# A change to a kernel

A Trainium2 kernel in Tile for eight cores. Each change is traced through the code before it is run; then its result is given, and at the end why.

## The inputs

From the reference program:

~~~python
D_MODEL = 1024
BATCH = 1
SEQ = 1024
DEPTH = 1
CONV_WIDTH = D_MODEL // 2
RWKV_WIDTH = D_MODEL - CONV_WIDTH
RWKV_HEAD = 64
RWKV_HEADS = RWKV_WIDTH // RWKV_HEAD
CONV_K = 31
DECAY_LORA = 64
A_LORA = 64
GATE_LORA = 160
D_FF = 2816
FFN_CONV_K = 3
N_RWKV_IN = 3 * RWKV_WIDTH + DECAY_LORA + A_LORA + GATE_LORA
N_IN = 2 * CONV_WIDTH + N_RWKV_IN
RWKV_SPLITS = (RWKV_WIDTH, 2 * RWKV_WIDTH, 3 * RWKV_WIDTH,
               3 * RWKV_WIDTH + DECAY_LORA, 3 * RWKV_WIDTH + DECAY_LORA + A_LORA)
RMS_EPS = 1e-6
LN_EPS = 1e-5
LNX_EPS = 64e-5
kernel_name = 'hymba_conformer_rwkv7_convffn_adaln'
~~~

The reference program's inputs, by name, type and shape, before any split over the cores:

~~~text
x: bfloat16 [1, 1024, 1024]
c: bfloat16 [1, 1024]
ada_w: bfloat16 [1, 1024, 6144]
ada_b: bfloat16 [1, 6144]
mix_pre_g: bfloat16 [1, 1024]
mix_post_g: bfloat16 [1, 1024]
w_in: bfloat16 [1, 1024, 2848]
conv_dw_w: bfloat16 [1, 31, 512]
conv_dw_b: bfloat16 [1, 512]
conv_ln_g: bfloat16 [1, 512]
conv_ln_b: bfloat16 [1, 512]
rwkv_mu: bfloat16 [1, 1824]
w0: bfloat16 [1, 512]
w2: bfloat16 [1, 64, 512]
a0: bfloat16 [1, 512]
a2: bfloat16 [1, 64, 512]
g2: bfloat16 [1, 160, 512]
k_k: bfloat16 [1, 512]
k_a: bfloat16 [1, 512]
r_k: bfloat16 [1, 8, 64]
lnx_g: bfloat16 [1, 512]
lnx_b: bfloat16 [1, 512]
w_out: bfloat16 [1, 1024, 1024]
ffn_pre_g: bfloat16 [1, 1024]
ffn_post_g: bfloat16 [1, 1024]
w_up: bfloat16 [1, 1024, 5632]
ffn_dw_w: bfloat16 [1, 3, 5632]
ffn_dw_b: bfloat16 [1, 5632]
w_down: bfloat16 [1, 2816, 1024]
~~~

## The kernel

This version passes the check below. Parts that the changes do not touch are left out, as marked.

~~~python
import numpy as np
import ml_dtypes
import concourse.tile as tile
import concourse.bass as bass
from concourse import mybir
from concourse.libnrt import PhysicalAddress
from concourse.replica_groups import get_dma_mask_from_physical, logical_to_physical_core_id
BF = mybir.dt.bfloat16
F32 = mybir.dt.float32
AF = mybir.ActivationFunctionType
OP = mybir.AluOpType
A8 = ("core_a", "core_b", "hbm")
GROUP = [list(range(8))]
NT = 22
HALF = 11
LOG2 = 0.6931471805599453
def input_shard_spec():
    return {"ada_w": (None, A8, None), "c": (None, A8)}
def _consts():
    p = np.arange(128)
    s = p % 64
    t = np.arange(64)
    ident = np.eye(128)
    bones = (p[:, None] // 64 == p[None, :] // 64).astype(np.float64)
# ... lines 25 to 33 left out
    ones = np.ones((128, 128))
    return np.concatenate([ident, bones, g1, g2, md, mo, ist, ones], axis=1).astype(ml_dtypes.bfloat16)
def kernel(tc, ins, outs):
    nc = tc.nc
    out = outs[0]
    V, S, G, T = nc.vector, nc.scalar, nc.gpsimd, nc.tensor
    NOSYNC = mybir.DependencyInfo(mybir.DependencyClass.NoSync, mybir.DependencyReason.DATA)
    after = {}
    class Ordered:
        def __init__(self, eng, key):
            self.eng, self.key = eng, key
        def __getattr__(self, name):
            f = getattr(self.eng, name)
            def call(*a, **kw):
                r = f(*a, **kw)
                if self.key in after:
                    tc.add_manual_dep(r.ins, after[self.key].ins.name, NOSYNC, reason="order")
                return r
            return call
    V, T, S = Ordered(V, "V"), Ordered(T, "T"), Ordered(S, "S")
    SYNC = mybir.DependencyInfo(mybir.DependencyClass.Sync, mybir.DependencyReason.DATA)
    const_np = _consts()
    const_d = nc.inline_tensor(const_np, name="kconst")
    flag_d = nc.inline_tensor(np.tile(np.array([[0, 1, 1, 1, 1, 1, 1, 1]], np.float32), (128, 1)), name="kflag")
    S.preload_act_table_set("natural_log_exp_and_others")
    big = tc.sbuf_pool(name="big", bufs=1)
    psp = tc.psum_pool(name="psp", bufs=1)
    big_p = big.__enter__()
    ps_p = psp.__enter__()
    PSB = {"A": 2, "Y": 2, "U": 1, "B": 3}
    def PS(shape=(128, 512), dt=F32, tag="A"):
        return ps_p.tile(list(shape), dt, tag=tag, bufs=PSB[tag], name="ps_" + tag)
    def mm(o, l, r, start=True, stop=True, **kw):
        return T.matmul(o, lhsT=l, rhs=r, start=start, stop=stop, **kw)
    def bc(ap, n):
        return ap.unsqueeze(2).broadcast_to([ap.shape[0], ap.shape[1], n])
    cst = big_p.tile([128, const_np.shape[1]], BF, name="cst")
    ident = cst[:, 0:128]
    bones = cst[:, 128:256]
# ... lines 73 to 77 left out
    ones = cst[:, 704:832]
    colA = big_p.tile([128, 128], F32, name="colA")
    colE = big_p.tile([128, 64], F32, name="colE")
    colC = big_p.tile([128, 136], F32, name="colC")
    colD = big_p.tile([128, 64], F32, name="colD")
    xT = big_p.tile([128, 8, 128], BF, name="xT")
    modR = big_p.tile([128, 32], F32, name="modR")
    wout = big_p.tile([128, 8, 1024], BF, tag="wout", name="wout")
    uyT = big_p.tile([128, 8, 128], BF, name="uyT")
    win = big_p.tile([128, 8, 2848], BF, tag="regA", name="win")
    ada_r = big_p.tile([128, 8, 2, 512], BF, tag="regB", name="ada_r")
    diag = big_p.tile([128, 4, 31, 128], BF, tag="regC", name="diag")
# ... lines 90 to 93 left out
    def t1k(shape=(128, 512), dt=BF):
        cnt[0] += 1
        return w.tile(list(shape), dt, tag="t1k", bufs=7, name=f"t1k_{cnt[0]}")
    def t2k(shape=(128, 512), dt=F32):
        cnt[0] += 1
        return w.tile(list(shape), dt, tag="t2k", bufs=6, name=f"t2k_{cnt[0]}")
# ... lines 100 to 102 left out
    ccol = w.tile([128, 1], BF, name="ccol")
# ... lines 104 to 110 left out
    flagt = w.tile([128, 8], F32, name="flagt")
    nc.scalar.dma_start(out=flagt[:], in_=flag_d[:, :])
    rA = w.tile([128, 128], BF, name="rA")
    rE = w.tile([64, 128], BF, name="rE")
    rB = w.tile([128, 128], BF, name="rB")
    rC = w.tile([128, 128], BF, name="rC")
    rD = w.tile([64, 128], BF, name="rD")
# ... lines 118 to 120 left out
    def rows(ap):
        return ap.rearrange("(r c) -> r c", c=128)
    small = []
    rowpos = {}
    def load_rows(t, tl, pos, name, n, src):
        rowpos[name] = (t, pos)
        small.append((tl[pos:pos + n, :], src))
        return pos + n
# ... lines 129 to 133 left out
    w2a2 = w.tile([128, 512], BF, name="w2a2")
    w0a0 = w.tile([1, 2, 512], BF, name="w0a0")
# ... lines 136 to 147 left out
    g2a = w.tile([128, 512], BF, name="g2a")
    g2b = w.tile([32, 512], BF, name="g2b")
# ... lines 150 to 155 left out
    small.append((rD[48:56, :], rows(ins["ffn_post_g"][0])))
    def cA(name, i=0):
        return cAr(name, 1, i)
    def cAr(name, n, i=0):
        t, q = rowpos[name]
        return (colA if t == "A" else colE)[:, q + i:q + i + n]
    def do_small(n):
        for _ in range(n):
            if small:
                o, i = small.pop(0)
                nc.sync.dma_start(out=o, in_=i)
    wv = ins["w_in"][0].rearrange("(k p) n -> p k n", p=128)
    bulk = []
    def crit():
        return tc.high_priority(offset=4000)
    def bulk_dma(o, i, depth=3):
        d = nc.sync.dma_start(out=o, in_=i)
        if len(bulk) >= depth:
            tc.add_manual_dep(d.ins, bulk[-depth].ins.name, SYNC, reason="pace")
        if bulk:
            tc.add_manual_dep(d.ins, bulk[-1].ins.name, NOSYNC, reason="order")
        bulk.append(d)
        return d
    RW = 1024
# ... lines 180 to 195 left out
    def load_up(t0, n, tag, hold=None, a0=0, a1=99, tl=None):
        if tl is None:
            tl = big_p.tile([128, 8, 2, n * 128], BF, tag=tag, name=f"wup{t0}")
        for a in range(a0, min(a1, n), 2):
            b = min(a + 2, n)
            for gv in range(2):
                base = gv * 2816 + t0 * 128
                d = bulk_dma(tl[:, :, gv, a * 128:b * 128], wuv[:, :, base + a * 128:base + b * 128])
                if hold is not None and a == a0:
                    tc.add_manual_dep(d.ins, hold.ins.name, SYNC, reason="hold")
        for i in range(n):
            wup[t0 + i] = (tl, i)
        return tl
    ev1 = w.tile([128, 8, 16], F32, name="ev1")
    ev2 = w.tile([128, 8, 32], F32, name="ev2")
    mnR = w.tile([128, 8, 128], BF, name="mnR")
    stR = w.tile([128, 8, 64], BF, name="stR")
    cctx = tc.collective(replica_groups=GROUP, shared_outs=[ev1[:], ev2[:], mnR[:], stR[:]], sems=4)
    cc = cctx.__enter__()
    epsc = w.tile([128, 4], F32, name="epsc")
# ... lines 216 to 219 left out
    mhalf = w.tile([128, 1], F32, name="mhalf")
    V.memset(mhalf[:], -0.5)
    eps6 = big_p.tile([128, 1], F32, name="eps6")
    V.memset(eps6[:], 1e-6)
    def sigmoid_steps(dst, src, tmp, post_bias=None):
        S.activation(tmp, src, AF.Exp, scale=-1.0)
        S.activation(tmp, tmp, AF.Ln, bias=1.0)
        if post_bias is None:
            return S.activation(dst, tmp, AF.Exp, scale=-1.0)
        return S.activation(dst, tmp, AF.Exp, scale=-1.0, bias=post_bias)
    cf = w.tile([128, 4], F32, name="cf")
    V.tensor_scalar(cf[:, 0:1], ccol[:], -40.0, None, OP.max)
    sigmoid_steps(cf[:, 1:2], cf[:, 0:1], cf[:, 2:3])
    csb = w.tile([128, 1], BF, name="csb")
# ... lines 234 to 237 left out
    mine1 = w.tile([128, 16], F32, name="mine1")
    V.tensor_copy(mine1[:], pm[:])
    cc.remote_dma_broadcast_einops(ev1[:], mine1[:], remote_sem=cc.sems[0], repeat="R p f -> S p R f")
    cc.wait_inc(cc.sems[0], 16, acquire=[ev1[:]])
    def cols(dst, src, n, on_act=False):
        pt = PS((128, 128), BF)
        T.transpose(pt[:, 0:n], src[0:n, :], ident[0:n, 0:n])
        if on_act:
            S.activation(dst[:, 0:n], pt[:, 0:n], AF.Copy)
        else:
            V.tensor_copy(dst[:, 0:n], pt[:, 0:n])
    def keep_warm(src, n):
        pw_ = PS()
        for _ in range(n):
            mm(pw_[:], ones, src)
# ... lines 253 to 255 left out
    ss = w.tile([128, 4], F32, name="ss")
    rst = w.tile([128, 4], F32, name="rst")
    flag = w.tile([128, 1], F32, name="flag")
# ... lines 259 to 277 left out
    colB = w.tile([128, 128], BF, name="colB")
    cols(colB, rB, 124, True)
    keep_warm(xn[:, 0:512], 3)
    modM = w.tile([128, 16], F32, name="modM")
    s1 = w.tile([128, 8], F32, name="s1")
    shf = w.tile([128, 8], F32, name="shf")
    hT = w.tile([128, 8, 160], BF, name="hT")
    hh = t1k((128, 8, 32))
    with crit():
        V.tensor_reduce(modM[:], ev1[:].rearrange("p r f -> p f r"), mybir.AxisListType.X, OP.add)
        V.tensor_tensor(modM[:], modM[:], cAr("ada_b", 16), OP.add)
        V.scalar_tensor_tensor(s1[:], modM[:, 8:16], 1.0, cAr("mix_pre_g", 8), OP.add, OP.mult)
        for k in range(8):
            if k % 2:
                S.activation(hT[:, k, 32:160], ptn[k % 2][:, k // 2, :], AF.Identity, scale=s1[:, k:k + 1], bias=modM[:, k:k + 1])
            else:
                V.tensor_scalar(hT[:, k, 32:160], ptn[k % 2][:, k // 2, :], s1[:, k:k + 1], modM[:, k:k + 1], OP.mult, OP.add)
        V.tensor_scalar(shf[:], modM[:, 0:8], flag[:], None, OP.mult)
        V.tensor_tensor(hh[:], pth[:], bc(s1[:], 32), OP.mult)
        V.tensor_tensor(hT[:, :, 0:32], hh[:], bc(shf[:], 32), OP.add)
    omu = w.tile([128, 15], F32, name="omu")
    V.tensor_scalar(omu[:], cAr("mu", 15), -1.0, 1.0, OP.mult, OP.add)
    def mkdiag(j):
        for a, b in ((0, 16), (16, 31)):
            G.tensor_tensor(diag[:, j, a:b, :], ident.unsqueeze(1).broadcast_to([128, b - a, 128]),
                            bc(colB[:, 0:124].rearrange("p (k j) -> p k j", j=4)[:, a:b, j], 128), OP.mult)
    for j in range(3):
        mkdiag(j)
    def proj(po, c0, m):
        for k in range(8):
            mm(po, win[:, k, c0:c0 + m], hT[:, k, :], start=(k == 0), stop=(k == 7))
    def shift(dst, po, mi, m=128):
        tmp = w.tile([128, 128], F32, tag="sht", bufs=3, name="sht")
        S.activation(tmp[0:m, :], po[0:m, 32:160], AF.Identity, scale=omu[0:m, mi:mi + 1])
        V.scalar_tensor_tensor(dst, po[0:m, 31:159], cA("mu", mi)[0:m, :], tmp[0:m, :], OP.mult, OP.add)
    rs = w.tile([128, 4, 128], BF, name="rs")
    ks = w.tile([128, 4, 128], BF, name="ks")
    vs = w.tile([128, 4, 128], BF, name="vs")
    def rkv_p(c0, h2, tag="A"):
        pp = PS((128, 2, 160), tag=tag)
        for i in range(2):
            proj(pp[:, i, :], c0 + (h2 * 2 + i) * 128, 128)
        return pp
    def rkv_s(pp, dst, m0, h2):
        for i in range(2):
            j = h2 * 2 + i
            shift(dst[:, j, :], pp[:, i, :], m0 + j)
    def rkv(dst, c0, m0, h2, tag="A"):
        rkv_s(rkv_p(c0, h2, tag), dst, m0, h2)
    uT = w.tile([128, 4, 160], BF, name="uT")
    pconv = PS((128, 4, 128), tag="Y")
    def u_proj_p(j, tag="A"):
        pu = PS((128, 2, 160), tag=tag)
        proj(pu[:, 0, :], j * 128, 128)
        proj(pu[:, 1, :], 512 + j * 128, 128)
        return pu
    def u_proj_s(j, pu):
        ug = w.tile([128, 160], F32, tag="ugt", bufs=3, name="ug")
        V.tensor_scalar(ug[:], pu[:, 1, :], -40.0, None, OP.max)
        us = w.tile([128, 160], F32, tag="ugt", bufs=3, name="us")
        sigmoid_steps(us[:], ug[:], ug[:])
        V.tensor_tensor(uT[:, j, :], pu[:, 0, :], us[:], OP.mult)
    uc = w.tile([128, 4, 128], BF, name="uc")
    def conv(j, q):
        for kk in range(8 * q, min(8 * q + 8, 31)):
            mm(pconv[:, j, :], diag[:, j, kk, :], uT[:, j, 2 + kk:2 + kk + 128], start=(kk == 0), stop=(kk == 30))
        if q == 3:
            S.activation(uc[:, j, :], pconv[:, j, :], AF.Identity, bias=cA("conv_dw_b", j))
    pl = PS((128, 3, 160))
    lor = t1k((128, 128), F32)
    lorb = t1k((128, 128))
    tn = t1k((128, 128), F32)
    tn2 = t1k((128, 128), F32)
    zw = t2k((128, 4, 128))
    za = t2k((128, 4, 128))
    cum = t2k((128, 512))
    cum8 = cum[:].rearrange("p (a b) -> p a b", b=64)
    scm = w.tile([128, 512], BF, name="scm")
    V.memset(scm[:], 1.0)
    V.memset(scm[:].rearrange("p (a b) -> p a b", b=64)[:, :, 0:1], 0.0)
    Eex = w.tile([128, 8, 65], BF, name="Eex")
    V.memset(Eex[:, :, 0:1], 1.0)
    Einv = w.tile([128, 4, 128], BF, name="Einv")
    Pend = w.tile([128, 8], F32, name="Pend")
    kx = t1k((128, 4, 128))
    sqk = t1k((128, 4, 128))
    inv = t2k((128, 512))
    invb = t1k((128, 4, 128))
    at = w.tile([128, 4, 128], BF, tag="at", bufs=1, name="at")
    kkn = t1k((128, 4, 128))
    bb = t1k((128, 4, 128))
    gd0 = w.tile([128, 128], F32, name="gd0")
    gd1 = w.tile([128, 128], F32, name="gd1")
    QR = [w.tile([128, 8, 64], BF, name=f"QR{q}") for q in range(2)]
    Bc = w.tile([128, 8, 64], BF, name="Bc")
    km = w.tile([128, 4, 128], BF, tag="km", bufs=1, name="km")
    k2 = w.tile([128, 4, 128], BF, name="k2")
    Kc = w.tile([128, 8, 64], BF, name="Kc")
    Bh = w.tile([128, 8, 64], BF, name="Bh")
    Kh = w.tile([128, 8, 64], BF, name="Kh")
    vc = w.tile([128, 4, 128], BF, tag="vc", bufs=1, name="vc")
    DiagP = w.tile([128, 8, 64], BF, name="DiagP")
    def v8(t):
        return t[:].rearrange("p a (c i) -> p (a c) i", c=2)
    with crit():
        proj(pl[:, 0, :], RW + 1536, 128)
        proj(pl[:, 1, :], RW + 1664, 128)
        proj(pl[0:32, 2, :], RW + 1792, 32)
        shift(lor[:], pl[:, 0, :], 12)
        V.tensor_scalar(tn[0:64, :], lor[0:64, :], 2.0, -40.0, OP.mult, OP.max)
        sigmoid_steps(tn2[0:64, :], tn[0:64, :], tn[0:64, :])
        V.tensor_scalar(lorb[0:64, :], tn2[0:64, :], 2.0, -1.0, OP.mult, OP.add)
        V.tensor_copy(lorb[64:128, :], lor[64:128, :])
# ... lines 391 to 396 left out
        for j in range(4):
            mm(pw[:, j, :], w0a0[0:1, 0, j * 128:(j + 1) * 128], ones[0:1, :], start=True, stop=False)
            mm(pw[:, j, :], w2a2[0:64, j * 128:(j + 1) * 128], lorb[0:64, :], start=False, stop=True)
        V.tensor_scalar(zw[:], pw[:], -40.0, None, OP.max)
        sigmoid_steps(zw[:], zw[:], zw[:], post_bias=mhalf[:])
        pa = PS((128, 4, 128))
        for j in range(4):
            mm(pa[:, j, :], w0a0[0:1, 1, j * 128:(j + 1) * 128], ones[0:1, :], start=True, stop=False)
            mm(pa[:, j, :], w2a2[64:128, j * 128:(j + 1) * 128], lorb[64:128, :], start=False, stop=True)
        V.tensor_scalar(za[:], pa[:], -40.0, None, OP.max)
        V.tensor_tensor_scan(cum[:], scm[:], zw[:].rearrange("p a b -> p (a b)"), 0.0, OP.mult, OP.add)
        for j in range(4):
            V.tensor_scalar(kx[:, j, :], ks[:, j, :], cA("k_k", j), None, OP.mult)
        V.tensor_tensor(sqk[:], kx[:], kx[:], OP.mult)
        S.activation(za[:], za[:], AF.Exp, scale=-1.0)
        S.activation(za[:], za[:], AF.Ln, bias=1.0)
        S.activation(at[:], za[:], AF.Exp, scale=-1.0)
        S.activation(Eex[:, :, 1:65], cum8, AF.Exp, scale=-1.0)
        S.activation(Einv[:].rearrange("p a b -> p (a b)"), cum[:], AF.Exp)
    with crit():
        psq = PS(tag="B")
        mm(psq[:], bones, sqk[:].rearrange("p a b -> p (a b)"))
        V.tensor_scalar(inv[:], psq[:], 1e-24, 2.0 ** 32, OP.max, OP.mult)
        S.activation(inv[:], inv[:], AF.Ln)
        inv_done = S.activation(invb[:].rearrange("p a b -> p (a b)"), inv[:], AF.Exp, scale=-0.5, bias=epsc[:, 3:4])
        V.tensor_tensor(kkn[:], kx[:], invb[:], OP.mult)
        V.tensor_tensor(bb[:], at[:], kkn[:], OP.mult)
        V.tensor_tensor(QR[0][:], v8(kkn), Eex[:, :, 0:64], OP.mult)
        Bc_done = V.tensor_tensor(Bc[:], v8(bb), v8(Einv), OP.mult)
    after["S"] = inv_done
    pvs = [rkv_p(RW + 1024, h2, "Y") for h2 in range(2)]
    pus = [u_proj_p(j) for j in range(2)]
    after["V"] = Bc_done
    oka = w.tile([128, 4], F32, name="oka")
    with crit():
        V.tensor_scalar(oka[:], cAr("k_a", 4), -1.0, 1.0, OP.mult, OP.add)
    S.activation(Pend[:].unsqueeze(2), cum8[:, :, 63:64], AF.Exp, scale=-1.0)
    with crit():
        G.tensor_tensor(Bh[:], Bc[:], bc(Pend[:], 64), OP.mult)
        G.tensor_tensor(DiagP[:], ist.unsqueeze(1).broadcast_to([128, 8, 64]), bc(Pend[:], 64), OP.mult)
    HC = [(h, c) for h in range(8) for c in range(2)]
    def ro(h):
        return slice(64 * (h % 2), 64 * (h % 2) + 64)
    def co(c):
        return slice(64 * c, 64 * c + 64)
    def mb(m, n=4):
        return m.unsqueeze(1).broadcast_to([128, n, m.shape[1]])
    def tile2(name, shape=(128, 4, 64), tag=None):
        return [w.tile(list(shape), BF, tag=f"{tag or name}_{e}", bufs=1, name=f"{name}_{e}") for e in range(2)]
    def half(tag="A", dt=F32):
        return PS((128, 4, 64), dt, tag=tag)
    Dm, Om, DT = tile2("Dm"), tile2("Om"), tile2("DT")
    RB, KQ, RK = tile2("RB"), tile2("KQ"), tile2("RK")
    P0T = tile2("P0T")
    pAs = []
    with crit():
        for e in range(2):
            pA = PS((128, 2, 4, 64), tag="B")
            for j in range(4):
                for c in range(2):
                    mm(pA[co(c), 0, j, :], Bc[ro(e), 2 * j + c, :], QR[0][ro(e), 2 * j + c, :])
                    pA_mm = mm(pA[co(c), 1, j, :], QR[0][ro(e), 2 * j + c, :], Bc[ro(e), 2 * j + c, :])
            V.tensor_tensor(DT[e][:], pA[:, 0, :, :], mb(mG1[:, 0:64]), OP.mult)
            V.tensor_tensor(Dm[e][:], pA[:, 1, :, :], mb(mD), OP.mult)
            V.tensor_tensor(P0T[e][:], DT[e][:], mb(ist), OP.add)
            pAs.append(pA)
        for e in range(2):
            V.tensor_tensor(Om[e][:], pAs[e][:, 1, :, :], mb(mO), OP.mult)
        for h2 in range(2):
            rkv_s(pvs[h2], vs, 8, h2)
    def f_m0():
        pm2 = PS((128, 32), tag="U")
        for j in range(32):
            mm(pm2[:, j:j + 1], ada[:, 2048 + j * 128:2048 + (j + 1) * 128], csb[:])
        mine2 = w.tile([128, 32], F32, name="mine2")
        V.tensor_copy(mine2[:], pm2[:])
        cc.remote_dma_broadcast_einops(ev2[:], mine2[:], remote_sem=cc.sems[3], repeat="R p f -> S p R f")
        cc.wait_inc(cc.sems[3], 16, acquire=[ev2[:]])
    after["T"] = pA_mm
    f_m0()
    load_up(0, 4, "regB")
# ... lines 478 to 483 left out
    rkv(rs, RW, 0, 1)
    after.clear()
    regA = load_up(4, 11, "regA", a1=4)
    RHS = w.tile([128, 8, 128], BF, tag="m2k", bufs=3, name="RHS")
    Vt = w.tile([128, 8, 64], BF, name="Vt")
    Bn = w.tile([128, 8, 64], BF, name="Bn")
    Kn = w.tile([128, 8, 64], BF, name="Kn")
    def tok_major(dst, src_of, scale=None, eng="s"):
        pt = PS((128, 4, 128), BF, tag="U")
        for j in range(4):
            T.transpose(pt[:, j, :], src_of(j), ident)
        i = pt[:].rearrange("p j (e k) -> p (j e) k", e=2)
        if scale is not None:
            S.activation(dst, i, AF.Copy, scale=scale)
        elif eng == "s":
            S.activation(dst, i, AF.Copy)
        else:
            V.tensor_copy(dst, i)
    def masked(dst, src, q, mk):
        for e in range(2):
            pg = half()
            for j in range(4):
                for c in range(2):
                    mm(pg[co(c), j, :], src[ro(e), 2 * j + c, :], QR[q][ro(e), 2 * j + c, :])
            S.activation(dst[e][:], pg[:], AF.Copy)
            G.tensor_tensor(dst[e][:], dst[e][:], mb(mk), OP.mult)
    def f_k2():
        for j in range(4):
            S.activation(km[:, j, :], at[:, j, :], AF.Identity, scale=cA("k_a", j), bias=oka[:, j:j + 1])
    def f_k3():
        V.tensor_tensor(k2[:], km[:], ks[:], OP.mult)
        V.tensor_tensor(Kc[:], v8(k2), v8(Einv), OP.mult)
        G.tensor_tensor(Kh[:], Kc[:], bc(Pend[:], 64), OP.mult)
    def f_v():
        pvm = PS(tag="U")
        mm(pvm[:], bones, vs[:].rearrange("p a b -> p (a b)"))
        V.scalar_tensor_tensor(vc[:].rearrange("p a b -> p (a b)"), pvm[:], -1.0 / 64,
                               vs[:].rearrange("p a b -> p (a b)"), OP.mult, OP.add)
        tok_major(Vt[:], lambda j: vc[:, j, :])
    def f_kq():
        for e in range(2):
            pg = half("U")
            for j in range(4):
                for c in range(2):
                    mm(pg[co(c), j, :], Kc[ro(e), 2 * j + c, :], QR[0][ro(e), 2 * j + c, :])
            V.tensor_tensor(KQ[e][:], pg[:], mb(mG2[:, 0:64]), OP.mult)
    def f_q():
        tok_major(RHS[:, :, 0:64], lambda j: QR[0][:, 2 * j:2 * j + 2, :].rearrange("p a b -> p (a b)"))
    def f_r():
        V.tensor_tensor(QR[1][:], v8(rs), Eex[:, :, 1:65], OP.mult)
        masked(RB, Bc, 1, mG1[:, 64:128])
    def f_rk():
        masked(RK, Kc, 1, mG2[:, 64:128])
    def f_bn():
        tok_major(Bn[:], lambda j: Bh[:, 2 * j:2 * j + 2, :].rearrange("p a b -> p (a b)"), scale=-1.0)
        tok_major(Kn[:], lambda j: Kh[:, 2 * j:2 * j + 2, :].rearrange("p a b -> p (a b)"))
    def f_kv():
        pkv = PS((128, 8, 64), tag="U")
        for h, c in HC:
            mm(pkv[co(c), h, :], KQ[h % 2][co(c), h // 2, :], Vt[co(c), h, :])
        S.activation(RHS[:, :, 64:128], pkv[:], AF.Copy)
    gs0 = t1k((128, 128))
    gs1 = t1k((128, 128))
    gg = w.tile([128, 4, 128], BF, name="gg")
    rk = w.tile([128, 4, 128], BF, tag="km", bufs=1, name="rk")
    brk = w.tile([128, 4, 128], BF, name="brk")
    A1 = w.tile([128, 4, 128], BF, tag="at", bufs=1, name="A1")
    A2 = w.tile([128, 4, 128], BF, tag="vc", bufs=1, name="A2")
    def f_g1():
        V.tensor_scalar(gd0[:], gd0[:], -40.0, None, OP.max)
        sigmoid_steps(gs0[:], gd0[:], gd0[:])
        V.tensor_scalar(gd1[0:32, :], gd1[0:32, :], -40.0, None, OP.max)
        sigmoid_steps(gs1[0:32, :], gd1[0:32, :], gd1[0:32, :])
    def f_g2():
        pgt = PS((128, 4, 128))
        for j in range(4):
            mm(pgt[:, j, :], g2a[:, j * 128:(j + 1) * 128], gs0[:], start=True, stop=False)
            mm(pgt[:, j, :], g2b[:, j * 128:(j + 1) * 128], gs1[0:32, :], start=False, stop=True)
        S.activation(gg[:], pgt[:], AF.Copy)
    def f_b1():
        V.tensor_tensor(rk[:], rs[:], k2[:], OP.mult)
        for j in range(4):
            V.tensor_scalar(brk[:, j, :], bones, cA("r_k", j), None, OP.mult)
    def f_b2():
        pb = PS((128, 4, 128))
        for j in range(4):
            mm(pb[:, j, :], brk[:, j, :], rk[:, j, :])
        V.tensor_tensor(A2[:], pb[:], vs[:], OP.mult)
    def f_b3():
        for j in range(4):
            V.scalar_tensor_tensor(A2[:, j, :], A2[:, j, :], cA("lnx_b", j), gg[:, j, :], OP.add, OP.mult)
    def f_b4():
        for j in range(4):
            S.activation(A1[:, j, :], gg[:, j, :], AF.Copy, scale=cA("lnx_g", j))
    mub = t1k((128, 128), F32)
    ud = w.tile([128, 4, 128], BF, name="ud")
    usq = t1k((128, 4, 128))
    ur = t1k((128, 128), F32)
    ul = t2k((128, 4, 128))
    ulc = t2k((128, 4, 128))
    def f_c1():
        pmu = PS((128, 128))
        for j in range(4):
            mm(pmu[:], ones, uc[:, j, :], start=(j == 0), stop=(j == 3))
        S.activation(mub[:], pmu[:], AF.Copy, scale=1.0 / 512)
    def f_c2():
        V.tensor_tensor(ud[:], uc[:], mub[:].unsqueeze(1).broadcast_to([128, 4, 128]), OP.subtract)
    def f_c3():
        V.tensor_tensor(usq[:], ud[:], ud[:], OP.mult)
        pvr = PS((128, 128))
        for j in range(4):
            mm(pvr[:], ones, usq[:, j, :], start=(j == 0), stop=(j == 3))
        S.activation(ur[:], pvr[:], AF.Ln, scale=1.0 / 512, bias=epsc[:, 1:2])
        S.activation(ur[:], ur[:], AF.Exp, scale=-0.5)
    def f_c4():
        V.tensor_tensor(ul[:], ud[:], ur[:].unsqueeze(1).broadcast_to([128, 4, 128]), OP.mult)
    def f_c5():
        for j in range(4):
            S.activation(ul[:, j, :], ul[:, j, :], AF.Identity, scale=cA("conv_ln_g", j), bias=cA("conv_ln_b", j))
    def f_c6():
        V.tensor_scalar(ulc[:], ul[:], -40.0, None, OP.max)
        sigmoid_steps(ulc[:], ulc[:], ulc[:])
    def f_c7():
        V.tensor_tensor(uyT[:, 0:4, :], ul[:], ulc[:], OP.mult)
    gtg = big_p.tile([128, 8], F32, name="gtg")
    s2 = big_p.tile([128, 8], F32, name="s2")
    gfc = big_p.tile([128, 8], F32, name="gfc")
    shB = big_p.tile([128, 8, 128], BF, name="shB")
    gfr = big_p.tile([128, 1024], BF, name="gfr")
    dgs = t2k((128, 8, 128), BF)
    def f_m1():
        cols(colC, rC, 128)
        ptD = PS((128, 64), BF)
        T.transpose(ptD[:, 0:64], rD[0:64, :], ident[0:64, 0:64])
        V.tensor_copy(colD[:], ptD[:])
        V.tensor_copy(colC[:, 128:132], colD[:, 0:4])
    def f_m2():
        V.tensor_reduce(modR[:], ev2[:].rearrange("p r f -> p f r"), mybir.AxisListType.X, OP.add)
        V.tensor_tensor(modR[:], modR[:], cAr("ada_b", 32, 16), OP.add)
        V.tensor_tensor(gtg[:], modR[:, 0:8], cAr("mix_post_g", 8), OP.mult)
        V.scalar_tensor_tensor(s2[:], modR[:, 16:24], 1.0, cAr("ffn_pre_g", 8), OP.add, OP.mult)
        V.tensor_tensor(gfc[:], modR[:, 24:32], colD[:, 48:56], OP.mult)
        G.tensor_copy(shB[:], bc(modR[:, 8:16], 128))
        G.tensor_tensor(dgs[:], mb(ident, 8), bc(gfc[:], 128), OP.mult)
    def f_m3():
        for q in range(2):
            pgf = PS()
            for k in range(4):
                mm(pgf[:, k * 128:(k + 1) * 128], ones, dgs[:, 4 * q + k, :])
            S.activation(gfr[:, q * 512:(q + 1) * 512], pgf[:], AF.Copy)
    def f_x():
        ptx = PS((128, 8, 128), BF)
        for k in range(8):
            T.transpose(ptx[:, k, :], xo[:, k * 128:(k + 1) * 128], ident)
        S.activation(xT[:], ptx[:], AF.Copy)
    urgent = [f_k2, f_k3, f_q, f_v, f_kq, f_kv, f_bn]
    convs = [lambda j=j, q=q: conv(j, q) for j in range(4) for q in range(4)]
    fillers = [f_g1] + convs[0:4] + [f_r, f_rk, f_b1] + convs[4:8]
    post = [convs[8:9], convs[9:10], convs[10:11], convs[11:12] + [f_g2], convs[12:13], convs[13:14] + [f_b4]]
    def f_y(c):
        pR = half("B")
        for h in range(8):
            mm(pR[ro(h), h // 2, :], XQ(h)[co(c)], RB[h % 2][co(c), h // 2, :])
        for h in range(8):
            mm(pYc[c][ro(h), h // 2, :], Vt[co(c), h, :], RK[h % 2][co(c), h // 2, :], start=(h < 2), stop=False)
            loc = mm(pYc[c][ro(h), h // 2, :], XV(h)[co(c)], RB[h % 2][co(c), h // 2, :], start=False, stop=False)
        rh = V.tensor_tensor(RhT[c][:], pR[:], chk(QR[1][:], c), OP.add)
        tc.add_manual_dep(rh.ins, loc.ins.name, SYNC, reason="row tiles")
    def fill(n=1):
        for _ in range(n):
            if fillers:
                fillers.pop(0)()
    def step(lhs, rhs, fins, nfill=1):
        with crit():
            step_(lhs, rhs, fins)
            if urgent:
                urgent.pop(0)()
        fill(nfill)
    def step_(lhs, rhs, fins):
        for e in range(2):
            po = half("B")
            STEP[0] += 1
            for j in range(4):
                for c in range(2):
                    mm(po[co(c), j, :], lhs[e][co(c), j, :], rhs[e][co(c), j, :])
            for f in fins:
                f(e, po)
    STEP = [0]
    def s_copy(dst):
        return lambda e, po: S.activation(dst[e][:], po[:], AF.Copy)
    def v_copy(dst):
        return lambda e, po: V.tensor_copy(dst[e][:], po[:])
    def v_add(dst, prev):
        return lambda e, po: V.tensor_tensor(dst[e][:], po[:], prev(e), OP.add)
# ... lines 678 to 685 left out
    Em, ET, F0T = tile2("Em"), tile2("ET"), late2("F0T", "Dm")
    step(Om, P2T, [v_add(F0T, lambda e: mb(ist)), s_copy(ET)])
    step(P2T, Om, [s_copy(Em)])
    E2, E2T, F1T, E4, F2T = (late2(*a) for a in (("E2", "D2"), ("E2T", "D2T"), ("F1T", "P1T"), ("E4", "D4"), ("F2T", "P0T")))
# ... lines 690 to 694 left out
    X = tile2("X", (128, 4, 128))
    def prod2(lhs, rhs, dst):
        with crit():
            prod2_(lhs, rhs, dst)
    def prod2_(lhs, rhs, dst):
        for e in range(2):
            po = PS((128, 4, 128), tag="B")
            for j in range(4):
                for c in range(2):
                    mm(po[co(c), j, :], lhs[e][co(c), j, :], rhs(e, j)[co(c)])
            if e == 0:
                S.activation(dst[e][:], po[:], AF.Copy)
            else:
                V.tensor_copy(dst[e][:], po[:])
    prod2(P2T, lambda e, j: RHS[:, 2 * j + e, :], X0)
    step(E4, F1T, [v_add(F2T, pv(F1T))])
    prod2(F2T, lambda e, j: X0[e][:, j, :], X)
    XQ = lambda h: X[h % 2][:, h // 2, 0:64]
    XV = lambda h: X[h % 2][:, h // 2, 64:128]
    def chk(t, c):
        return t.rearrange("p (j c) k -> p j c k", c=2)[:, :, c, :]
    def mmd(o, l, r, **kw):
        for q in range(2):
            last = mm(o[64 * q:64 * q + 64], l, r, **kw)
        return last
    Mm, Nm = late2("Mm", "Em"), late2("Nm", "ET")
    MTd = w.tile([128, 4, 64], BF, name="MTd")
    with crit():
        pMT = half("B")
        for h in range(8):
            mm(pMT[ro(h), h // 2, :], Bn[co(0), h, :], XQ(h)[co(0)])
        V.tensor_tensor(MTd[:], pMT[:], chk(DiagP[:], 0), OP.add)
        for c in (1, 0):
            pMN = PS((128, 2, 4, 64), tag="B")
            for h in range(8):
                mm(pMN[ro(h), 0, h // 2, :], XQ(h)[co(c)], Bn[co(c), h, :])
            for h in range(8):
                mm(pMN[ro(h), 1, h // 2, :], Kn[co(c), h, :], Vt[co(c), h, :], start=True, stop=False)
                mm(pMN[ro(h), 1, h // 2, :], Bn[co(c), h, :], XV(h)[co(c)], start=False, stop=True)
            V.tensor_tensor(Mm[c][:], pMN[:, 0, :, :], chk(DiagP[:], c), OP.add)
            S.activation(Nm[c][:], pMN[:, 1, :, :], AF.Copy)
    mnS = w.tile([128, 8, 128], BF, tag="m2k", bufs=3, name="mnS")
    def par(t, e):
        return t.rearrange("p (j e) k -> p j e k", e=2)[:, :, e, :]
    with crit():
        for e in range(2):
            pc = PS((128, 4, 128), tag="B")
            for j in range(4):
                mmd(pc[:, j, 0:64], MTd[ro(e), j, :], Mm[1][ro(e), j, :])
                mmd(pc[:, j, 64:128], Mm[1][ro(e), j, :], Nm[0][ro(e), j, :], start=True, stop=False)
                mmd(pc[:, j, 64:128], ist[ro(e), :], Nm[1][ro(e), j, :], start=False, stop=True)
            if e == 0:
                S.activation(par(mnS[:], e), pc[:], AF.Copy)
            else:
                mn_done = V.tensor_copy(par(mnS[:], e), pc[:])
    cc.remote_dma_broadcast_einops(mnR[:], mnS[:], remote_sem=cc.sems[1], rearrange="R p S f -> S p R f")
    cc.wait_inc(cc.sems[1], 16, acquire=[mnR[:]])
    fill(99)
    RhT = late2("RhT", "DT")
    stS = w.tile([128, 8, 64], BF, name="stS")
    G.memset(stS[:, 0, :], 0.0)
    with crit():
        after["V"] = V.tensor_copy(stS[:, 1, :], mnR[:, 0, 64:128])
    for r in range(1, 7):
        with crit():
            pst = PS((128, 64), tag="B")
            after["T"] = mmd(pst[:], mnR[0:64, r, 0:64], stS[0:64, r, :])
            after["V"] = V.tensor_tensor(stS[:, r + 1, :], pst[:], mnR[:, r, 64:128], OP.add)
        for f in post[r - 1]:
            f()
    cc.remote_dma_broadcast_einops(stR[:], stS[:], remote_sem=cc.sems[2], rearrange="R p S f -> S p R f")
    cc.wait_inc(cc.sems[2], 16, acquire=[stR[:]])
    cctx.__exit__(None, None, None)
    del after["V"]
    for f in convs[14:16]:
        f()
    pYc = [PS((128, 4, 64), tag="Y") for _ in range(2)]
    f_y(0)
    f_y(1)
    for f in (f_c1, f_b2, f_m1, f_c2, f_c3, f_c4, f_x, f_b3, f_c5, f_m2, f_c6, f_c7):
        f()
    pO = [PS((128, 4, 128), tag="B") for _ in range(2)]
    def wout_u(i):
        for k in range(4):
            mm(pO[i // 4][:, i % 4, :], wout[:, k, i * 128:(i + 1) * 128], uyT[:, k, :], start=False, stop=(k == 3 and i % 4 == 3))
    with crit():
        pS1 = half()
        S1T = t1k((128, 4, 64))
        for h in range(8):
            mm(pS1[ro(h), h // 2, :], Mm[0][ro(h), h // 2, :], stR[ro(h), h, :])
        st_in = V.tensor_tensor(S1T[:], pS1[:], Nm[0][:], OP.add)
        for c in range(2):
            for h in range(8):
                st = stR[ro(h), h, :] if c == 0 else S1T[ro(h), h // 2, :]
                mm(pYc[c][ro(h), h // 2, :], st, RhT[c][ro(h), h // 2, :], start=False, stop=(h >= 6))
        pyv = []
        for c in range(2):
            ysq = t1k((128, 4, 64))
            S.activation(ysq[:], pYc[c][:], AF.Square)
            pyv.append(half())
            mm(pyv[c][:].rearrange("p a b -> p (a b)"), bones, ysq[:].rearrange("p a b -> p (a b)"))
        for c in range(2):
            cs = slice(64 * c, 64 * c + 64)
            yo = t1k((128, 4, 64))
            V.tensor_tensor(yo[:], pYc[c][:], A1[:, :, cs], OP.mult)
            yr = t1k((128, 4, 64), F32)
            S.activation(yr[:], pyv[c][:], AF.Ln, scale=1.0 / 64, bias=epsc[:, 2:3])
            yr2 = t1k((128, 4, 64))
            S.activation(yr2[:], yr[:], AF.Exp, scale=-0.5)
            yd = t1k((128, 4, 64))
            V.tensor_tensor(yd[:], yo[:], yr2[:], OP.mult)
            V.tensor_tensor(uyT[:, 4:8, cs], yd[:], A2[:, :, cs], OP.add)
            for i in range(8):
                for k in range(4, 8):
                    yo_mm = mm(pO[i // 4][:, i % 4, cs], wout[:, k, i * 128:(i + 1) * 128], uyT[:, k, cs], start=(k == 4 and i % 4 == 0 and c == 0), stop=False)
    after["T"] = yo_mm
    for i in range(8):
        wout_u(i)
    f_m3()
    after.clear()
    load_up(4, 11, "regA", st_in, 4, 99, regA)
    load_up(15, 7, "regC")
    p1.__exit__(None, None, None)
    p2 = tc.sbuf_pool(name="p2", bufs=1)
    w2p = p2.__enter__()
    wdn = w2p.tile([128, NT, 1024], BF, name="wdn")
    for q in range(0, NT, 2):
        bulk_dma(wdn[:, q:q + 2, :], wdv[:, q:q + 2, :])
    gat = big_p.tile([128, 8, 1024], BF, tag="wout", name="gat")
    zh = [w2p.tile([128, 9, 4 * n], BF, name=f"zh{n}") for n in (12, 10)]
    for z in zh:
        V.memset(z[:, 0, :], 0.0)
    cctx2 = tc.collective(replica_groups=GROUP, shared_outs=[zh[0][:], zh[1][:]], sems=2)
    cc2 = cctx2.__enter__()
    def tsum(dst, parts, eps):
        ps = PS((128, 128))
        for k in range(8):
            mm(ps[:], ones, parts(k), start=(k == 0), stop=(k == 7))
        tmp = w2p.tile([128, 128], F32, tag="rs", bufs=2, name="rs")
        S.activation(tmp[:], ps[:], AF.Ln, scale=1.0 / 1024, bias=eps)
        return S.activation(dst[:], tmp[:], AF.Exp, scale=-0.5)
    def over4(t):
        return t[:].unsqueeze(1).broadcast_to([128, 4, 128])
    msq = [w2p.tile([128, 4, 128], BF, tag=f"tb{q}", name=f"msq{q}") for q in range(2)]
    S.activation(msq[0][:], pO[0][:], AF.Square)
    S.activation(msq[1][:], pO[1][:], AF.Square)
    mr = w2p.tile([128, 128], BF, name="mr")
    mg = [w2p.tile([128, 4, 128], BF, name=f"mg{q}") for q in range(2)]
    for q in (1, 0):
        V.tensor_tensor(mg[q][:], pO[q][:], bc(gtg[:, 4 * q:4 * q + 4], 128), OP.mult)
    tsum(mr, lambda k: msq[k // 4][:, k % 4, :], eps6[:])
    keep_warm(msq[1][:].rearrange("p a b -> p (a b)"), 6)
    x2T = w2p.tile([128, 8, 128], BF, name="x2T")
    xsq = w2p.tile([128, 8, 128], BF, tag="ta0", name="xsq")
    for q in range(2):
        sl = slice(4 * q, 4 * q + 4)
        V.tensor_tensor(mg[q][:], mg[q][:], over4(mr), OP.mult)
        V.tensor_tensor(x2T[:, sl, :], mg[q][:], xT[:, sl, :], OP.add)
        if q == 0:
            S.activation(xsq[:, sl, :], x2T[:, sl, :], AF.Square)
        else:
            V.tensor_tensor(xsq[:, sl, :], x2T[:, sl, :], x2T[:, sl, :], OP.mult)
    xrb = w2p.tile([128, 128], BF, name="xrb")
    xg = w2p.tile([128, 8, 128], BF, tag="ta1", name="xg")
# ... lines 859 to 863 left out
    tc.add_manual_dep(pre.ins, rs_exp.ins.name, NOSYNC, reason="order")
    x2 = w2p.tile([128, 1024], BF, name="x2")
    def final_rows():
        ptx2 = PS((128, 8, 128), BF)
        for k in range(8):
            T.transpose(ptx2[:, k, :], x2T[:, k, :], ident)
        S.activation(x2[:], ptx2[:].rearrange("p a b -> p (a b)"), AF.Copy)
    final_rows()
    h2T = w2p.tile([128, 8, 128], BF, name="h2T")
    for q in range(2):
        sl = slice(4 * q, 4 * q + 4)
        V.tensor_tensor(xg[:, sl, :], xg[:, sl, :], over4(xrb), OP.mult)
        V.tensor_tensor(h2T[:, sl, :], xg[:, sl, :], shB[:, sl, :], OP.add)
    for r in range(8):
        G.memset(gat[:, r, :], 0.0)
    act = w2p.tile([128, NT, 128], BF, name="act")
    cva = w2p.tile([128, 2, NT, 128], BF, name="cva")
    zl = [w2p.tile([128, 2, n, 2], BF, name=f"zl{n}") for n in (12, 10)]
    def fw_col(tap, tl):
        q = tap * 44 + tl
        return colC[:, q:q + 1]
    def fb_col(tl):
        return colD[:, 4 + tl:5 + tl]
    pD = [PS(tag="B") for _ in range(2)]
    def down(k, qs=(0, 1)):
        for q in qs:
            mm(pD[q][:], act[:, k, :], wdn[:, k, q * 512:(q + 1) * 512], start=(k == 0), stop=(k == NT - 1))
    def halo(hf, t0, n):
        with crit():
            cc2.remote_dma_broadcast_einops(zh[hf][:, 1:9, :], zl[hf][:].rearrange("p a b c -> p (a b c)"),
                                            remote_sem=cc2.sems[hf], repeat="R p f -> S p R f")
        cc2.wait_inc(cc2.sems[hf], 16, acquire=[zh[hf][:]])
        zp = w2p.tile([128, 2, n, 2], F32, name=f"zp{hf}")
        V.tensor_copy(zp[:].rearrange("p a b c -> p (a b c)"), zh[hf][:, bass.ds(pid_v, 1), :].rearrange("p a b -> p (a b)"))
        pr = w2p.tile([128, 2, n, 2], F32, name=f"pr{hf}")
        V.tensor_copy(pr[:], cva[:, :, t0:t0 + n, 0:2])
        cw = colC[:, 0:132].rearrange("p (t g m) -> p t g m", t=3, g=2)[:, :, :, t0:t0 + n]
        for zi, tap, tok in ((0, 0, 0), (1, 1, 0), (1, 0, 1)):
            tmpa = w2p.tile([128, 2, n], F32, name=f"tmpa{hf}{zi}{tok}")
            V.tensor_tensor(tmpa[:], zp[:, :, :, zi], cw[:, tap, :, :], OP.mult)
            added = V.tensor_tensor(pr[:, :, :, tok], pr[:, :, :, tok], tmpa[:], OP.add)
        sgh = w2p.tile([128, n, 2], F32, name=f"sgh{hf}")
# ... lines 906 to 909 left out
    for gi, (g0, g1) in enumerate(groups):
        n = g1 - g0
        hf, t0 = (0, 0) if gi < 3 else (1, 12)
        for gv in range(2):
            tag = "AYAYU"[(2 * gi + gv) % 5]
# ... lines 915 to 922 left out
            if gv == 0:
                for i in range(n):
                    S.activation(cv[:, i, :], pz[:, i, :], AF.Identity, scale=fw_col(2, g0 + i), bias=fb_col(g0 + i))
                V.tensor_copy(zlo, pz[:, 0:n, 126:128])
                for i in range(n):
# ... lines 928 to 930 left out
            else:
                zt = w2p.tile([128, 4, 128], BF, tag="zt", bufs=3, name="zt")
                S.activation(zt[:, 0:n, :], pz[:, 0:n, :], AF.Copy)
                V.tensor_copy(zlo, zt[:, 0:n, 126:128])
                c1 = w2p.tile([128, 4, 128], BF, tag="c1", bufs=2, name="c1")
                c0 = w2p.tile([128, 4, 128], BF, tag="c0", bufs=2, name="c0")
                G.tensor_tensor(c1[:, 0:n, :], zt[:, 0:n, :], bc(colC[:, 44 + NT + g0:44 + NT + g1], 128), OP.mult)
                G.tensor_tensor(c0[:, 0:n, :], zt[:, 0:n, :], bc(colC[:, NT + g0:NT + g1], 128), OP.mult)
                for i in range(n):
                    t = NT + g0 + i
                    if i == 3:
                        V.tensor_scalar(cv[:, i, :], zt[:, i, :], fw_col(2, t), fb_col(t), OP.mult, OP.add)
                    else:
                        S.activation(cv[:, i, :], pz[:, i, :], AF.Identity, scale=fw_col(2, t), bias=fb_col(t))
                V.tensor_tensor(cv[:, :, 1:128], cv[:, :, 1:128], c1[:, 0:n, 0:127], OP.add)
                V.tensor_tensor(cv[:, :, 2:128], cv[:, :, 2:128], c0[:, 0:n, 0:126], OP.add)
        sg = w2p.tile([128, 4, 128], BF, tag="sg", bufs=2, name="sg")
        S.activation(sg[:, 0:n, :], cva[:, 0, g0:g1, :], AF.Silu)
        V.tensor_tensor(act[:, g0:g1, :], sg[:, 0:n, :], cva[:, 1, g0:g1, :], OP.mult)
        if gi == 2:
            silu0, fix0, after["V"] = halo(0, 0, 12)
        if gi == 3:
            after["V"], after["S"] = fix0, silu0
        if gi >= 4:
            for k in range(6 * gi - 24, 6 * gi - 18):
                down(k)
    after.clear()
    last_silu = halo(1, 12, 10)[0]
    cctx2.__exit__(None, None, None)
# ... lines 960 to 962 left out
    tc.add_manual_dep(pre.ins, last_silu.ins.name, NOSYNC, reason="order")
# ... lines 964 to 966 left out
    fs = w2p.tile([128, 4], F32, name="fs")
    fj = w2p.tile([128, 512], BF, tag="tb0", name="fj")
    pg = [w2p.tile([128, 512], F32, tag=f"ta{q}", name=f"pg{q}") for q in range(2)]
    for q in range(2):
        S.activation(fj[:], pD[q][:], AF.Square, accum_out=fs[:, q:q + 1])
        if q == 0:
            S.activation(fs[:, 2:3], fs[:, 0:1], AF.Identity, scale=1.0 / 1024, bias=eps6[:])
    for q in range(2):
        V.tensor_tensor(pg[q][:], pD[q][:], gfr[:, q * 512:(q + 1) * 512], OP.mult)
    S.activation(fs[:, 3:4], fs[:, 1:2], AF.Ln, scale=1.0 / 1024, bias=fs[:, 2:3])
    fr = w2p.tile([128, 1], F32, name="fr")
    S.activation(fr[:], fs[:, 3:4], AF.Exp, scale=-0.5)
    QS = [slice(q * 256, (q + 1) * 256) for q in range(4)]
    ov = out[0].rearrange("(r p) f -> p r f", p=128)
    for q in range(4):
        V.scalar_tensor_tensor(gat[:, 0, QS[q]], pg[q // 2][:, (q % 2) * 256:(q % 2) * 256 + 256], fr[:], x2[:, QS[q]], OP.mult, OP.add)
        if q % 2:
            sl = slice((q - 1) * 256, (q + 1) * 256)
            nc.sync.dma_start(out=ov[:, 0, sl], in_=gat[:, 0, sl])
    for arm in tc.SwitchCoreId([mybir.EngineType.Pool], n=128):
# ... lines 987 to 989 left out
        if rank == 0:
# ... lines 991 to 995 left out
            for q in range(4):
                cc3.wait_inc(cc3.sems[q], total, acquire=[gat[:, 1:8, QS[q]]])
        else:
            to = PhysicalAddress.from_phys(root)
            for q in range(4):
# ... lines 1001 to 1009 left out
~~~

## The check

Each version is built for the chip and then run in the instruction-level simulator with its race detector on. The run must end, and the outputs must be finite and agree with the reference within bounds. A version can fail by a data race, a semaphore race, a deadlock, NaN or inf, wrong values, a read of memory that it has not written, or a refusal by the build. The simulator fills memory that was never written with NaN and refuses most reads of bytes that still belong to an earlier tile. Tile gives a tile its slot at its first write; tiles of one tag take their slots in the order in which the code first writes them, while other ready work may be reordered; a deadlock over slots is found when the kernel is built.

## Change 1, to the kernel above

~~~diff
--- before.py
+++ after.py
@@ -594,17 +594,23 @@
         for j in range(4):
             mm(pvr[:], ones, usq[:, j, :], start=(j == 0), stop=(j == 3))
         S.activation(ur[:], pvr[:], AF.Ln, scale=1.0 / 512, bias=epsc[:, 1:2])
-        S.activation(ur[:], ur[:], AF.Exp, scale=-0.5)
+        after["S"] = S.activation(ur[:], ur[:], AF.Exp, scale=-0.5)
     def f_c4():
         V.tensor_tensor(ul[:], ud[:], ur[:].unsqueeze(1).broadcast_to([128, 4, 128]), OP.mult)
     def f_c5():
         for j in range(4):
-            S.activation(ul[:, j, :], ul[:, j, :], AF.Identity, scale=cA("conv_ln_g", j), bias=cA("conv_ln_b", j))
+            if j % 2:
+                V.tensor_scalar(ul[:, j, :], ul[:, j, :], cA("conv_ln_g", j), cA("conv_ln_b", j), OP.mult, OP.add)
+            else:
+                S.activation(ul[:, j, :], ul[:, j, :], AF.Identity, scale=cA("conv_ln_g", j), bias=cA("conv_ln_b", j))
+            if j % 2:
+                V.tensor_scalar(ulc[:, j - 1:j + 1, :], ul[:, j - 1:j + 1, :], -40.0, None, OP.max)
     def f_c6():
-        V.tensor_scalar(ulc[:], ul[:], -40.0, None, OP.max)
-        sigmoid_steps(ulc[:], ulc[:], ulc[:])
+        for h in (slice(0, 2), slice(2, 4)):
+            sigmoid_steps(ulc[:, h, :], ulc[:, h, :], ulc[:, h, :])
     def f_c7():
-        V.tensor_tensor(uyT[:, 0:4, :], ul[:], ulc[:], OP.mult)
+        for h in (slice(0, 2), slice(2, 4)):
+            V.tensor_tensor(uyT[:, h, :], ul[:, h, :], ulc[:, h, :], OP.mult)
     gtg = big_p.tile([128, 8], F32, name="gtg")
     s2 = big_p.tile([128, 8], F32, name="s2")
     gfc = big_p.tile([128, 8], F32, name="gfc")
@@ -623,8 +629,8 @@
         V.tensor_tensor(gtg[:], modR[:, 0:8], cAr("mix_post_g", 8), OP.mult)
         V.scalar_tensor_tensor(s2[:], modR[:, 16:24], 1.0, cAr("ffn_pre_g", 8), OP.add, OP.mult)
         V.tensor_tensor(gfc[:], modR[:, 24:32], colD[:, 48:56], OP.mult)
+        G.tensor_tensor(dgs[:], mb(ident, 8), bc(gfc[:], 128), OP.mult)
         G.tensor_copy(shB[:], bc(modR[:, 8:16], 128))
-        G.tensor_tensor(dgs[:], mb(ident, 8), bc(gfc[:], 128), OP.mult)
     def f_m3():
         for q in range(2):
             pgf = PS()
@@ -765,19 +771,19 @@
     cc.remote_dma_broadcast_einops(stR[:], stS[:], remote_sem=cc.sems[2], rearrange="R p S f -> S p R f")
     cc.wait_inc(cc.sems[2], 16, acquire=[stR[:]])
     cctx.__exit__(None, None, None)
-    del after["V"]
-    for f in convs[14:16]:
+    for f in (f_m1, f_b2, convs[14], convs[15], f_m2, f_x, f_b3):
         f()
     pYc = [PS((128, 4, 64), tag="Y") for _ in range(2)]
     f_y(0)
     f_y(1)
-    for f in (f_c1, f_b2, f_m1, f_c2, f_c3, f_c4, f_x, f_b3, f_c5, f_m2, f_c6, f_c7):
-        f()
+    with crit():
+        f_c1()
     pO = [PS((128, 4, 128), tag="B") for _ in range(2)]
     def wout_u(i):
         for k in range(4):
             mm(pO[i // 4][:, i % 4, :], wout[:, k, i * 128:(i + 1) * 128], uyT[:, k, :], start=False, stop=(k == 3 and i % 4 == 3))
-    with crit():
+    pyv, yos, yrs = [], [], []
+    def y_state():
         pS1 = half()
         S1T = t1k((128, 4, 64))
         for h in range(8):
@@ -786,31 +792,50 @@
         for c in range(2):
             for h in range(8):
                 st = stR[ro(h), h, :] if c == 0 else S1T[ro(h), h // 2, :]
-                mm(pYc[c][ro(h), h // 2, :], st, RhT[c][ro(h), h // 2, :], start=False, stop=(h >= 6))
-        pyv = []
+                after["T"] = mm(pYc[c][ro(h), h // 2, :], st, RhT[c][ro(h), h // 2, :], start=False, stop=(h >= 6))
         for c in range(2):
             ysq = t1k((128, 4, 64))
-            S.activation(ysq[:], pYc[c][:], AF.Square)
+            after["S"] = S.activation(ysq[:], pYc[c][:], AF.Square)
             pyv.append(half())
-            mm(pyv[c][:].rearrange("p a b -> p (a b)"), bones, ysq[:].rearrange("p a b -> p (a b)"))
+            after["T"] = mm(pyv[c][:].rearrange("p a b -> p (a b)"), bones, ysq[:].rearrange("p a b -> p (a b)"))
+            yos.append(t1k((128, 4, 64)))
+            V.tensor_tensor(yos[c][:], pYc[c][:], A1[:, :, 64 * c:64 * c + 64], OP.mult)
+        return st_in
+    def y_rms():
+        for c in range(2):
+            yr = t1k((128, 4, 64), F32)
+            S.activation(yr[:], pyv[c][:], AF.Ln, scale=1.0 / 64, bias=epsc[:, 2:3])
+            yrs.append(t1k((128, 4, 64)))
+            after["S"] = S.activation(yrs[c][:], yr[:], AF.Exp, scale=-0.5)
+    def y_out():
         for c in range(2):
             cs = slice(64 * c, 64 * c + 64)
-            yo = t1k((128, 4, 64))
-            V.tensor_tensor(yo[:], pYc[c][:], A1[:, :, cs], OP.mult)
-            yr = t1k((128, 4, 64), F32)
-            S.activation(yr[:], pyv[c][:], AF.Ln, scale=1.0 / 64, bias=epsc[:, 2:3])
-            yr2 = t1k((128, 4, 64))
-            S.activation(yr2[:], yr[:], AF.Exp, scale=-0.5)
             yd = t1k((128, 4, 64))
-            V.tensor_tensor(yd[:], yo[:], yr2[:], OP.mult)
+            V.tensor_tensor(yd[:], yos[c][:], yrs[c][:], OP.mult)
             V.tensor_tensor(uyT[:, 4:8, cs], yd[:], A2[:, :, cs], OP.add)
             for i in range(8):
                 for k in range(4, 8):
-                    yo_mm = mm(pO[i // 4][:, i % 4, cs], wout[:, k, i * 128:(i + 1) * 128], uyT[:, k, cs], start=(k == 4 and i % 4 == 0 and c == 0), stop=False)
+                    last = mm(pO[i // 4][:, i % 4, cs], wout[:, k, i * 128:(i + 1) * 128], uyT[:, k, cs], start=(k == 4 and i % 4 == 0 and c == 0), stop=False)
+        return last
+    def warm(n):
+        pkw = PS(tag="U")
+        for _ in range(n):
+            mm(pkw[:], ones, cst[:, 0:512])
+    with crit():
+        f_c2()
+        st_in = y_state()
+        f_c3()
+        y_rms()
+        f_c4()
+        yo_mm = y_out()
+        f_c5()
+        f_c6()
+        f_c7()
+    del after["S"]
+    f_m3()
     after["T"] = yo_mm
     for i in range(8):
         wout_u(i)
-    f_m3()
     after.clear()
     load_up(4, 11, "regA", st_in, 4, 99, regA)
     load_up(15, 7, "regC")
~~~

### Trace

1. Hunks in order.
- Hunk 1: `f_c3` now stores the `ur` Exp in `after["S"]`. `f_c5` puts odd j on VectorE and clamps into `ulc` per pair. `f_c6` and `f_c7` work in halves (tag t2k tiles `ul`, `ulc`, and `uyT`).
- Hunk 2: `dgs` (t2k) is now written before `shB`, both on GpSimd.
- Hunk 3: `del after["V"]` goes. `f_m1, f_b2, convs[14], convs[15], f_m2, f_x, f_b3` run before `f_y`, and `f_c1` goes into `crit()`.
- Hunk 4: the y block is split into `y_state`, `y_rms` and `y_out`, which update `after["T"]` and `after["S"]`. `f_c2` to `f_c7` are interleaved with them, `f_m3` moves before `wout_u`, and `warm` is defined. Tags touched include PSUM A, Y, B; SBUF t1k, t2k.

2. Hunk 1, `f_c5`. Is the VectorE form legal, and is every byte of `ulc` written before its read?
- `cA("conv_ln_g", j)` returns one fp32 column of `colA` or `colE`, so the two pointer scalars share a dtype.
- j=0: ScalarE writes `ul[:, 0]`. j=1: VectorE writes `ul[:, 1]`, then clamps `ul[:, 0:2]` into `ulc[:, 0:2]`.
- j=2: ScalarE writes `ul[:, 2]`. j=3: VectorE writes `ul[:, 3]` and clamps `2:4`.
- `f_c6` then reads 0:2 and 2:4, and `f_c7` covers `uyT[:, 0:4]` in the same halves. All four blocks are covered, by `ulc[:, j - 1:j + 1, :]` at j=1 and j=3.

3. Hunk 2. Does `dgs` first have its inputs?
- `gfc` is written by the preceding `V.tensor_tensor(gfc[:], ...)`, and `ident` comes from `cst`. Neither depends on `shB`, and GpSimd touches only SBUF here. The swap changes no value.

4. Hunk 3, moved reads.
- `f_m2` reads `colD[:, 48:56]`; `f_m1`, first in the new list, writes `colD`.
- `f_b2` reads `brk`, `rk` and `vs`. `f_b1` is in `fillers`, which is empty after `fill(99)`, before the list.
- `f_b3` reads `gg`, written by `f_g2` in `post[3]`, and `A2`, written by `f_b2` two places earlier than `convs[14]`.
- `A1` comes from `f_b4` in `post[5]`.
- Every producer precedes its reader.

5. Hunk 3, the kept `after["V"]`. It names the last addition of the state loop, r=6, traced before everything here. Edges from later VectorE instructions to it point backwards, so they form no loop by themselves; `after.clear()` ends them.

6. PSUM slots in the new list. `PSB = {"A": 2, "Y": 2, "U": 1, "B": 3}`, and each tile fills a bank.
- Tag A: the `cols` tile, `ptD`, `pb`, `ptx`, then `pmu`. Each is evacuated inside its own function, so two slots suffice.
- Tag Y: `pconv` is last read by the `uc` Identity in `convs[15]`, traced before `pYc` is written.
- Tag B: the two `pR` tiles are freed by the `RhT` additions; `pO[0]` and `pO[1]` follow. No shortage there.

7. t1k, bufs=7. First writes: `mub`, `S1T`, `ysq0`, `yos0`, `ysq1`, `yos1`, `usq`, `ur`, `yr0`, `yrs0`, `yr1`, `yrs1`, `yd0`, `yd1`.
- At `yrs1` the tiles that must still be held are `yos0`, `yos1`, `ur`, `yrs0`, `yr1` and `yrs1`: six. At `yd0`, `ur` can be gone after `f_c4`. Seven slots from a free pool are enough.

8. t2k, bufs=6. The new order is `dgs`, `ul`, `ulc`; `zw`, `za`, `cum` and `inv` have had their last reads well before. Three live tiles fit.

9. Tag A in the new crit block, traced by first write.
- `y_state`: `pS1 = half()` takes one of the two A slots. It is read by `S1T`'s addition and then freed.
- c=0: `pyv.append(half())`, then the `bones` matmul writes `pyv[0]`: an A slot. c=1: `pyv[1]` takes an A slot, reusing the one `pS1` leaves.
- At the end of `y_state` both A slots hold `pyv[0]` and `pyv[1]`. Nothing in `y_state` reads them.
- Next comes `f_c3`: `pvr = PS((128, 128))`, default tag "A". Its first matmul `mm(pvr[:], ones, usq[:, 0, :], ...)` needs a third A slot.
- Can a slot come free first? The only readers are in `y_rms`: `S.activation(yr[:], pyv[c][:], AF.Ln, ...)`, one per c.

10. Can the scheduler pull the `yr` Ln of c=0 ahead of `pvr`? Its data, `pyv[0]`, is ready. But `S` is `Ordered`, and `f_c3` has just run `after["S"] = S.activation(ur[:], ur[:], AF.Exp, scale=-0.5)`. When `y_rms` is traced, `call` adds `tc.add_manual_dep(r.ins, after["S"].ins.name, NOSYNC, ...)` to that Ln, so it must follow the `ur` Exp.

11. The chain in full:
- `yr` Ln (c=0) after `ur` Exp, by `after["S"]`;
- `ur` Exp after `ur` Ln, by data in `ur`;
- `ur` Ln after the four `pvr` matmuls, by data in `pvr`;
- the first `pvr` matmul after an A slot is freed;
- the slot is freed only after the Ln of `pyv[0]` or `pyv[1]`.
For c=1 the Ln carries a later `after["S"]`, the c=0 `yrs` Exp, so it is behind the same Ln. The circle closes with no free edge.

12. Could first writes run in another order, `pvr` before `pyv[1]`? Tiles of one tag are first written in code order, and `y_state` precedes `f_c3`. Could the earlier version have met this? There `f_c3` ran whole, with its `ur` Ln reading `pvr`, before `pS1` was written, and no `after["S"]` was set there. The change brings in both halves of the cycle.

13. Remaining places.
- `f_m3` takes two A tiles after `y_rms`, each evacuated at once.
- `warm` is never called.
- `yo_mm` is returned from `y_out` as `last`, and `st_in` from `y_state`, so both names exist for the lines below. `pO`'s start and stop flags are unchanged.

14. Weighing. Values and initialised reads check out; the one fault is step 11's cycle over PSUM tag A, present on every schedule because the edge on the Ln is explicit and the slot order is fixed. No other fault competes. The forecast is a slot deadlock, to be found when the kernel is built.

Verdict before the run: it deadlocks (chance of passing: 4 in 100).

### Result

The version deadlocked.

~~~text
concourse.bass_interp.DeadlockException: Deadlock detected!
Tile gat_1852 (needed by I-1940, InstMemset from kernel.py::903) is waiting for a slot of tag 'wout' of pool 'big' (bufs=1); all of that tag's slots are held by wout_108.
Tile ps_A_1675 (needed by I-1676, InstMatmult from kernel.py::48) is waiting for a slot of tag 'A' of pool 'psp' (bufs=2); all of that tag's slots are held by ps_A_1664, ps_A_1670.
If the tiles on a line above must be live at the same time, raise bufs= for their tag or give some of them another tag.
Core 0, ins I-1677, InstMatmult from kernel.py::48 deadlocked waiting for instruction I-1676, InstMatmult from kernel.py::48 to start in instruction I-1677
Core 0, ins I-1678, InstMatmult from kernel.py::48 deadlocked waiting for instruction I-1677, InstMatmult from kernel.py::48 to start in instruction I-1678
Core 0, ins I-1687, InstActivation from kernel.py::48 deadlocked waiting for instruction I-1685, InstAct
~~~

## Trying a fix

Steps 9 to 11 found this: `ps_A_1675`, needed by I-1676, fits `pvr`, and the holders `ps_A_1664` and `ps_A_1670` fit `pyv[0]` and `pyv[1]`. The `wout` line is likely a consequence; the I-1687 line is cut. `pvr` needs a slot outside tag A.

~~~diff
--- before.py
+++ after.py
@@ -591,5 +591,5 @@
     def f_c3():
         V.tensor_tensor(usq[:], ud[:], ud[:], OP.mult)
-        pvr = PS((128, 128))
+        pvr = PS((128, 128), tag="U")
         for j in range(4):
             mm(pvr[:], ones, usq[:, j, :], start=(j == 0), stop=(j == 3))
~~~

Tag U has one slot, its printed earlier tiles are evacuated in their own functions, and `warm` is never called. The `pvr` matmuls can then start, the `ur` Exp can run, and both `yr` Ln instructions can free tag A for `f_m3`. PSUM still totals 8 banks. What remains is a user of U or t1k in left-out lines, or a second fault hidden so far; the seven t1k slots recount as enough. Chance of passing: 88 in 100.

The patched version passed the check.

The run confirms that moving `pvr` to tag `U` ends the slot cycle; the patched version was not run on a chip. The patch cures the fault and keeps every part of the change. `pvr` now depends on the single `U` slot, so it cannot overlap another tile of that tag: a call of `warm`, so far never made, would compete for it. Another tag is not the only way out, though the try says that `pvr` "needs a slot outside tag A": by the code, calling `y_rms` before `f_c3` would also open the circle, since both `yr` Ln instructions would then read the `pyv` tiles before `pvr` asks for a slot. That order was not run.

## Why change 1 failed

The deciding rule is that a slot comes free only after the last use of its tile, and that, while the build orders the instructions, an explicit order on that use can close the circle as data can. Both halves come from the code: `PSB` gives tag `A` two slots, and `Ordered` adds the edge from `after["S"]`. Before the change all of `f_c3` came before `pS1` and the `pyv` tiles, and no `after["S"]` was set there.

On a chip. The build stops while the instructions are being ordered, so no program exists and nothing reaches a chip.

The trace in hindsight. Step 9 decided it by counting `pyv[0]`, `pyv[1]` and `pvr` against two slots; steps 10 and 11 closed the circle through `after["S"]`. Step 4 is false in one place: "`A2`, written by `f_b2` two places earlier than `convs[14]`". In `(f_m1, f_b2, convs[14], ...)` it stands one place earlier; the conclusion that it precedes `f_b3` stands. The recounts hold: six t1k tiles at `yrs1` under `bufs=7`, three t2k tiles under `bufs=6`, `f_g2` in `post[3]`, `f_b4` in `post[5]`. The trace named no second fault, and the patched version, which changes only the tag of `pvr`, passed.

To carry over. When a change interleaves functions that share a tag, in PSUM or in SBUF, count the tiles of that tag whose last use is still to come at each first write. Where no slot is left, check whether the use that would free one has been ordered, by data or by an explicit edge, behind the tile that is waiting.
